# A change to a kernel

A Trainium2 kernel in Tile. Each change is traced through the code before it is run; then its result is given, and at the end why.

## The inputs

From the reference program:

~~~python
D_MODEL = 1024
BATCH = 1
SEQ = 512
DEPTH = 2
GRID_W = 64
CTX_LEN = 256
HEAD_DIM = 64
N_BRANCH = 4
BRANCH_WIDTH = D_MODEL // N_BRANCH
A_HEADS = BRANCH_WIDTH // HEAD_DIM
B_HEADS = BRANCH_WIDTH // HEAD_DIM
B_GROUPS = 2
B_STATE = 128
B_CONV = 5
C_HEADS = BRANCH_WIDTH // HEAD_DIM
NA_WIN_R = 8
NA_WIN_C = 16
NA_QBLK = 16
NA_KSPAN = 32
D_HEADS = BRANCH_WIDTH // HEAD_DIM
D_KV_HEADS = 2
D_KV_WIDTH = D_KV_HEADS * HEAD_DIM
Q_BLOCK = 128
ROPE_BASE = 10000.0
SCAN_CHUNK = 64
LN_EPS = 1e-6
FFN_HIDDEN = -(-8 * D_MODEL // (3 * 256)) * 256
SSD_CONV_CH = BRANCH_WIDTH + 2 * B_GROUPS * B_STATE
IN_SPLITS = ((BRANCH_WIDTH,) * 5
             + (BRANCH_WIDTH, SSD_CONV_CH, B_HEADS, B_HEADS)
             + (BRANCH_WIDTH,) * 3
             + (BRANCH_WIDTH, D_KV_WIDTH, D_KV_WIDTH)
             + (N_BRANCH * D_MODEL,))
IN_COLS = sum(IN_SPLITS)
IN_OFFSETS = [int(o) for o in np.cumsum(IN_SPLITS)[:-1]]
DEEPNORM_ALPHA = (2.0 * DEPTH) ** 0.25
~~~

The reference program's inputs, by name, type and shape:

~~~text
x: float32 [1, 512, 1024]
c: float32 [1, 1024]
ctx: float32 [1, 256, 1024]
c_ctx: float32 [1024]
ada_w: float32 [2, 1024, 6144]
ada_b: float32 [2, 6144]
w_in: float32 [2, 1024, 7688]
hgrn_lb: float32 [2, 2, 256]
hgrn_norm: float32 [2, 256]
ssd_conv_w: float32 [2, 5, 768]
ssd_conv_b: float32 [2, 768]
ssd_dt_bias: float32 [2, 2, 4]
ssd_a_log: float32 [2, 2, 4]
ssd_d: float32 [2, 4]
ssd_norm: float32 [2, 256]
na_rpb: float32 [2, 4, 15, 31]
q_norm: float32 [2, 64]
k_norm: float32 [2, 64]
w_branch: float32 [2, 4, 256, 1024]
w_out: float32 [2, 1024, 1024]
ln1_g: float32 [2, 1024]
ln1_b: float32 [2, 1024]
ffn_w_up: float32 [2, 1024, 5632]
ffn_w_down: float32 [2, 2816, 1024]
ln2_g: float32 [2, 1024]
ln2_b: float32 [2, 1024]
~~~

## The kernel

This version passes the check below. Parts that the changes do not touch are left out, as marked.

~~~python
import math
from contextlib import ExitStack
import numpy as np
import concourse.bass as bass
import concourse.tile as tile
from concourse import mybir
from concourse._compat import with_exitstack
from concourse.masks import make_identity
F32 = mybir.dt.float32
F32R = mybir.dt.float32r
U8 = mybir.dt.uint8
I32 = mybir.dt.int32
AF = mybir.ActivationFunctionType
ALU = mybir.AluOpType
AX = mybir.AxisListType
PSUM = bass.MemoryType.PSUM
DRAM = bass.MemoryType.DRAM
P = 128
D = 1024
KT = D // P
NL = 512
NC_ = 256
NT = NL + NC_
TI = NT // P
DEPTH = 2
NP = (4, 2, 3)
FILL0 = (9, 3, 1, 0, 1, 1)
FILL1 = (12, 2, 1, 0, 1, 1)
GRID_W = 64
HID = 2816
IN_COLS = 7688
ALPHA = (2.0 * DEPTH) ** 0.25
EPS = 1e-6
NEG = -1.0e30
O_AQ, O_AFF, O_AFB, O_AV, O_AG = 0, 256, 512, 768, 1024
O_BZ, O_BX, O_DT = 1280, 1536, 2304
O_CQ, O_CK, O_CV = 2312, 2568, 2824
O_DQ, O_DK, O_GATE = 3080, 3336, 3592
_c2 = -(0.5 ** (1 / 3))
_c1 = (-_c2 / 2) ** (1 / 3)
RS = (-((_c1 / 2) ** (1 / 3)), _c1, _c2)
RS_GUESS = float(1597463007 + math.log2(-RS[0]) * 2 ** 23 - 2 ** 31)
LEVELS = (64, 32, 16, 8, 4, 2, 1)
def host_constants():
# ... lines 45 to 56 left out
    tri[:, 5] = ((i[:, None] // 64) == (i[None, :] // 64)) / 64.0
    t = np.arange(NL)
    inv = (np.float32(10000.0) ** (-np.arange(16, dtype=np.float32) / np.float32(16))).astype(np.float32)
    ang = np.stack([(t // GRID_W).astype(np.float32)[:, None] * inv,
                    (t % GRID_W).astype(np.float32)[:, None] * inv], 1)
    rope = np.stack([np.cos(ang), np.sin(ang)], 1).astype(np.float32)
    rope = rope.reshape(NL // P, P, 2, 2, 16).transpose(1, 0, 2, 3, 4)
    colmask = np.zeros((16, 8, 3, 32), np.float32)
    for n, (c0, k0) in enumerate(((0, 0), (16, 8), (48, 32))):
        win0 = np.clip(c0 + np.arange(16) - 8, 0, GRID_W - 16)[:, None]
        kc = k0 + np.arange(32)[None, :]
        inw = (kc >= win0) & (kc < win0 + 16)
        colmask[:, :, n, :] = np.where(inw, np.float32(0), np.float32(NEG))[:, None, :]
# ... lines 70 to 73 left out
def block_kernel(ctx, tc, t, out, dbg=None):
    nc = tc.nc
    dbg = dbg or {}
    cur = [""]
    def mark(label):
        cur[0] = label
        dbg.get("mark", lambda label: None)(label)
    kp = ctx.enter_context(tc.tile_pool(name="kp", bufs=1))
    wt = ctx.enter_context(tc.tile_pool(name="wt", bufs=1))
    sm = ctx.enter_context(tc.tile_pool(name="sm", bufs=2))
    ps = ctx.enter_context(tc.tile_pool(name="ps", bufs=1, space=PSUM))
    dr = ctx.enter_context(tc.tile_pool(name="dr", bufs=1, space=DRAM))
    uid = [0]
    def nm(s):
        uid[0] += 1
        return f"{s}_{uid[0]}"
    def pm():
        return ps.tile([P, 512], F32, tag="pm", name=nm("pm"), bufs=2)
    def pl():
        return ps.tile([P, 512], F32, tag="pl", name=nm("pl"), bufs=2)
    def pq():
        return ps.tile([P, 512], F32, tag="pq", name=nm("pq"), bufs=3)
    pw_n = [0]
    def pw():
        pw_n[0] += 1
        return pl() if pw_n[0] % 2 else pq()
    def pacc():
        return ps.tile([P, 512], F32, tag="po", name=nm("po"), bufs=1)
    mm = nc.tensor.matmul
    ident = kp.tile([P, P], F32, name="ident")
    make_identity(nc, ident)
    masks = kp.tile([P, 6, 64], U8, name="masks")
    tri = kp.tile([P, 6, P], F32, name="tri")
    rope = kp.tile([P, NL // P, 2, 2, 16], F32, name="rope")
    colmask = kp.tile([P, 3, 32], F32, name="colmask")
    U, LGT, LGE, ULT, ONES, OBLK = (tri[:, n, :] for n in range(6))
    eps = kp.tile([P, 1], F32, name="eps")
    nc.vector.memset(eps, EPS)
    eps4 = kp.tile([P, 1], F32, name="eps4")
    nc.vector.memset(eps4, 4.0 * EPS)
    mhalf = kp.tile([P, 1], F32, name="mhalf")
    nc.vector.memset(mhalf, -0.5)
    NV = 60 + 12 + 4 + 4 + 8
    vec = kp.tile([P, NV], F32, name="vec")
    def load_constants(mf, vrow):
        nc.sync.dma_start(mf[:, :384], t["c_masks"].rearrange("p n s -> p (n s)"))
        nc.vector.tensor_copy(masks.rearrange("p n s -> p (n s)"), mf[:, :384])
        nc.sync.dma_start(tri, t["c_tri"])
        nc.sync.dma_start(rope, t["c_rope"])
        nc.sync.dma_start(colmask, t["c_colmask"])
        nc.vector.memset(vrow, 0.0)
        nc.sync.dma_start(vrow[0:60, :], t["ssd_conv_w"].rearrange("l j (c p) -> (l j c) p", p=P))
        nc.sync.dma_start(vrow[60:72, :], t["ssd_conv_b"].rearrange("l (c p) -> (l c) p", p=P))
        nc.sync.dma_start(vrow[72:76, :], t["hgrn_norm"].rearrange("l (c p) -> (l c) p", p=P))
        nc.sync.dma_start(vrow[76:80, :], t["ssd_norm"].rearrange("l (c p) -> (l c) p", p=P))
        nc.sync.dma_start(vrow[80:88, :], t["hgrn_lb"].rearrange("d l (c p) -> (d l c) p", p=P))
        pv = pm()
        nc.tensor.transpose(pv[:, :P], vrow, ident)
        nc.vector.tensor_copy(vec, pv[:, :NV])
    def convw(l, j, c):
        n = (l * 5 + j) * 6 + c
        return vec[:, n:n + 1]
    def convb(l, c):
        return vec[:, 60 + l * 6 + c:61 + l * 6 + c]
    def hnorm(l, c):
        return vec[:, 72 + l * 2 + c:73 + l * 2 + c]
    def snorm(l, c):
        return vec[:, 76 + l * 2 + c:77 + l * 2 + c]
    lbc = kp.tile([P, 3, 4], F32, name="lbc")
    def lower_bounds():
        e = sm.tile([P, 2, 2, 2], F32, tag="lb1", name=nm("lb1"))
        m = sm.tile([P, 2, 2], F32, tag="lb2", name=nm("lb2"))
        v = vec[:, 80:88].rearrange("p (d l c) -> p d l c", d=2, l=2)
        nc.vector.tensor_tensor(m, v[:, :, 0, :], v[:, :, 1, :], op=ALU.max)
        for l in range(2):
            nc.vector.tensor_tensor(e[:, :, l, :], v[:, :, l, :], m, op=ALU.subtract)
        nc.scalar.activation(e, e, AF.Exp)
        s = sm.tile([P, 2, 2], F32, tag="lb3", name=nm("lb3"))
        nc.vector.tensor_tensor(s, e[:, :, 0, :], e[:, :, 1, :], op=ALU.add)
        nc.vector.reciprocal(s, s)
        f = sm.tile([P, 2, 2], F32, tag="lb4", name=nm("lb4"))
        nc.vector.tensor_tensor(f, e[:, :, 1, :], s, op=ALU.mult)
        f2 = f.rearrange("p d c -> p (d c)")
        nc.vector.tensor_scalar(lbc[:, 0, :], f2, -1.0, 1.0, op0=ALU.mult, op1=ALU.add)
        nc.vector.tensor_scalar(lbc[:, 1, :], f2, 1.0, -1.0, op0=ALU.mult, op1=ALU.add)
        nc.vector.tensor_scalar(lbc[:, 2, :], f2, 1.0, 1e-18, op0=ALU.mult, op1=ALU.add)
    tiny = kp.tile([P, 1], F32, name="tiny")
    nc.vector.memset(tiny, 1e-18)
    WN = 1056
    def wload(src, a, b):
        wf = wt.tile([P, WN], F32, tag="wf", name=nm("wf"), bufs=2)
        wh = wt.tile([P, WN], F32R, tag="wh", name=nm("wh"), bufs=4)
        wl = wt.tile([P, WN], F32R, tag="wl", name=nm("wl"), bufs=4)
        n = 0
        for s in (src if isinstance(src, list) else [src]):
            k = s.shape[-1]
            nc.sync.dma_start(wf[:, :a * b].rearrange("p (a b) -> p a b", a=a)[:, :, n:n + k], s)
            n += k
        assert n == b
        nc.gpsimd.tensor_scalar(wh[:, :a * b], wf[:, :a * b], 1.0, 0.0, op0=ALU.mult, op1=ALU.add)
        nc.vector.tensor_tensor(wl[:, :a * b], wf[:, :a * b], wh[:, :a * b].bitcast(F32), op=ALU.subtract)
        return (wh[:, :a * b].rearrange("p (a b) -> p a b", a=a),
                wl[:, :a * b].rearrange("p (a b) -> p a b", a=a))
    def wchunk(w, cols, r0=0, nk=8):
        b = sum(n for _, n in cols)
        res = []
        for k0 in range(0, nk, 4):
            a = min(4, nk - k0)
            rows = w[r0 + k0 * P:r0 + (k0 + a) * P, :]
            src = [rows[:, c0:c0 + n].rearrange("(k p) c -> p k c", p=P) for c0, n in cols]
            h_, l_ = wload(src, a, b)
            for k in range(a):
                res.append((h_[:, k, :], l_[:, k, :]))
        pieces(ahead["n"], ahead["lim"])
        return res
    def mm3(po, lhs, rhs):
        n = len(lhs)
        for k in range(n):
            (ah, al), (bh, bl) = lhs[k], rhs[k]
            mm(po, ah, bh, start=(k == 0), stop=False)
            mm(po, ah, bl, start=False, stop=False)
            mm(po, al, bh, start=False, stop=(k == n - 1))
    CG = (0, NC_)
    LG = (NC_, NT)
    class H:
        def __init__(self, tl, nk):
            self.t = tl
            self.nk = nk
        def sl(self, c0, c1, k0=0, nk=None):
            nk = nk or self.nk
            return [(self.t[:, 0, k, c0:c1], self.t[:, 1, k, c0:c1]) for k in range(k0, k0 + nk)]
    def new_h(pool):
        return H(pool.tile([P, 2, KT, NT], F32R, tag="h", name=nm("h"), bufs=1), KT)
    def cm(W, col, h, groups, ps_=None):
        w = [(a[:, col:col + P], b[:, col:col + P]) for a, b in W]
        for g in groups:
            po = (ps_ or pl)()[:, :g[1] - g[0]]
            mm3(po, w, h.sl(*g))
            yield po, g
    def tm(W, col, n, h, i):
        po = pl()[:, :n]
        mm3(po, h.sl(i * P, (i + 1) * P), [(a[:, col:col + n], b[:, col:col + n]) for a, b in W])
        return po
    cT = kp.tile([P, KT, 16, 2], F32, name="cT")
    modc = {v: kp.tile([P, DEPTH, KT, 2], F32, name=f"modc{v}") for v in (0, 1, 3, 4)}
    garow = kp.tile([P, 256], F32, name="garow")
    def load_c(tp):
        cv = tp.tile([16, P], F32, name="cv")
        nc.sync.dma_start(cv[0:8, :], t["c"].rearrange("o (k p) -> (o k) p", p=P))
        nc.sync.dma_start(cv[8:16, :], t["c_ctx"].rearrange("(k p) -> k p", p=P))
        cs = tp.tile([16, P], F32, name="cs")
        nc.scalar.activation(cs, cv, AF.Silu)
        pv = pm()
        nc.tensor.transpose(pv[:, :16], cs, ident[:16, :16])
        nc.vector.tensor_copy(cT, pv[:, :16].rearrange("p (s k) -> p k s", s=2).unsqueeze(2).to_broadcast([P, KT, 16, 2]))
    ahead = {"todo": [(l, v) for l in range(DEPTH) for v in range(6)][2:], "gen": None, "n": 0, "lim": (0, 0), "w": None, "b": None}
    def ada(l, v):
        po = pacc()[:, :256]
        ab = ahead["b"]()
        for k in range(KT):
            mark(f'ada{v}')
            wf = ahead["w"]()
            nc.sync.dma_start(wf, t["ada_w"][l, k * P:(k + 1) * P, v * D:(v + 1) * D])
            if k == 0:
                for j in range(4):
                    c0 = v * D + j * 256
                    nc.scalar.dma_start(ab[32 * j:32 * j + 32, :], t["ada_b"][l:l + 1, c0:c0 + 256].broadcast_to([32, 256]))
            for j in range(4):
                mm(po[32 * j:32 * j + 32, :], cT[:, k].rearrange("p r s -> p (r s)"),
# ... lines 243 to 256 left out
    def pieces(n, until=(DEPTH, 0)):
        was = cur[0]
        while n > 0:
            if not ahead["todo"] or ahead["todo"][0] >= until:
                return
            if ahead["gen"] is None:
                ahead["gen"] = ada(*ahead["todo"][0])
            if next(ahead["gen"], 0) == 0:
                ahead["gen"] = None
                ahead["todo"].pop(0)
            else:
                n -= 1
            mark(was)
    def ada_to(l, v):
        pieces(10 ** 6, (l, v))
        if ahead["gen"] is not None:
            l, v = ahead["todo"][0]
            pieces(10 ** 6, (l, v + 1))
    def ada_tiles(w, b):
        ada_to(0, 0)
        ahead.update(w=w, b=b)
    def ada_w():
        return wt.tile([P, WN], F32, tag="wf", name=nm("wa"), bufs=2)[:, :D]
    def shift_scale(l, which):
        b, a = (modc[0], modc[1]) if which == 1 else (modc[3], modc[4])
        return (lambda k, s: a[:, l, k, s:s + 1], lambda k, s: b[:, l, k, s:s + 1])
    def gate_row(pool, l, which, s):
        g = pool.tile([P, D], F32, tag=f"grow{s}", name=nm("grow"), bufs=1)
        row = garow
        for hf in range(2):
            po = pm()
            for j in range(2):
                q = 32 * (2 * hf + j) + s
                mm(po[:, j * 256:(j + 1) * 256], ident[:, q:q + 1].to_broadcast([P, P]), row, start=True, stop=True)
            nc.scalar.copy(g[:, hf * 512:(hf + 1) * 512], po)
        return g
    def rsqrt(z, v, q):
        V = nc.vector
        V.tensor_scalar(z.bitcast(I32), v.bitcast(I32), -0.5, RS_GUESS, op0=ALU.mult, op1=ALU.add)
        one = z.shape[-1] == 1
        for c in RS:
            if one:
                V.scalar_tensor_tensor(q, z, v, z, op0=ALU.mult, op1=ALU.mult)
            else:
                V.tensor_tensor(q, z, z, op=ALU.mult)
                V.tensor_tensor(q, q, v, op=ALU.mult)
            V.scalar_tensor_tensor(z, q, -3.0 * c * c, z, op0=ALU.add, op1=ALU.mult)
    def rsqrt1(z, v):
        nc.gpsimd.tensor_tensor(z, v, mhalf, op=ALU.pow)
    def ln_stats(src, st=None):
        if st is None:
            st = sm.tile([P, 2, 6], F32, tag="st", name=nm("st"))
            for hf in range(2):
                nc.vector.bn_stats(st[:, hf, :], src[:, hf * 512:(hf + 1) * 512])
        mv = sm.tile([P, 5], F32, tag="mv", name=nm("mv"))
        nc.vector.bn_aggr(mv[:, 0:2], st)
        nc.vector.tensor_scalar(mv[:, 2:3], mv[:, 1:2], EPS, None, op0=ALU.add)
        rsqrt1(mv[:, 3:4], mv[:, 2:3])
        return mv[:, 0:1], mv[:, 3:4]
    def ln_apply(dst, src):
        m, rs = ln_stats(src)
        nb = sm.tile([P, 1], F32, tag="nb", name=nm("nb"))
        nc.vector.scalar_tensor_tensor(nb, m, -1.0, rs, op0=ALU.mult, op1=ALU.mult)
        nc.scalar.activation(dst, src, AF.Identity, scale=rs, bias=nb)
    def modulate(tp, h, i, xhs, fs, nd=0):
        s = 1 if i < 2 else 0
        for k2 in range(0, KT, 2):
            hf = tp.tile([P, 2, 2 * P], F32, tag="hf", name=nm("hf"), bufs=2)
# ... lines 325 to 329 left out
            for m in range(2):
                k = k2 + m
                if (k * nd) % 8 < nd:
                    nc.vector.tensor_scalar(hf[:, m], po[:, m], fs[0](k, s), fs[1](k, s), op0=ALU.mult, op1=ALU.add)
                else:
                    nc.scalar.activation(hf[:, m], po[:, m], AF.Identity, scale=fs[0](k, s), bias=fs[1](k, s))
            hi = h.t[:, 0, k2:k2 + 2, i * P:(i + 2) * P]
            nc.gpsimd.tensor_scalar(hi, hf, 1.0, 0.0, op0=ALU.mult, op1=ALU.add)
            nc.vector.tensor_tensor(h.t[:, 1, k2:k2 + 2, i * P:(i + 2) * P], hf, hi.bitcast(F32), op=ALU.subtract)
    def dump(name, ap):
        if name in dbg:
            nc.sync.dma_start(dbg[name], ap)
    def bcast_dram(ap1, n):
        return ap1.broadcast_to([P, n])
    def mixing(l, h, hpool, W0):
        last = l == DEPTH - 1
        w_in = t["w_in"][l]
        both = [CG, LG]
        qg = [LG] if last else both
        i0 = 2 if last else 0
        qtiles = list(range(i0, TI))
        a0 = 2 * i0
        with tc.tile_pool(name=f"mx{l}", bufs=1, reuse_waits="tile") as mp:
            GB = 1552
            def g6(name, dt=F32):
                return mp.tile([P, GB], dt, tag="g", name=nm(name), bufs=12)
            def s2(shape):
                n = int(np.prod(shape[1:]))
                tl = mp.tile([P, 512], F32, tag="s", name=nm("s"), bufs=11)[:, :n]
                if len(shape) == 2:
                    return tl
                names = ["a", "b", "c", "d"][:len(shape) - 1]
                return tl.rearrange(f"p ({' '.join(names)}) -> p {' '.join(names)}", **dict(zip(names, shape[1:])))
            def small(shape, name, dt=F32, bufs=2):
                return mp.tile(shape, dt, tag=name, name=nm(name), bufs=bufs)
            def tu(tl):
                return tl[:, :1536].rearrange("p (i u s) -> p i u s", i=6, u=2)
            def au(tl):
                return tl[:, :1536].rearrange("p (a s) -> p a s", a=12)
            def tiles_of(tl, g, u):
                return tu(tl)[:, g[0] // P:g[1] // P, u, :]
            def t3(ap):
                return ap.rearrange("p (i s) -> p i s", s=P)
            outs = {}
            def new_out(n):
                hi = g6(f"bo{n}h", F32R)
                lo = g6(f"bo{n}l", F32R)
                outs[n] = [x[:, :1536].rearrange("p (u s) -> p u s", u=2) for x in (hi, lo)]
                return outs[n]
            def hgrn_cols():
                mark("hgrn_cols")
                q, kf, kb, v = (g6(n) for n in ("aq", "akf", "akb", "av"))
                W = W0[0]
                W1 = W0[1]
                if l == 0:
                    for n, po in enumerate(W0[2]):
                        nc.scalar.activation(tiles_of((q, kf)[n // 2], LG, n % 2), t3(po), (AF.Copy, AF.Sigmoid)[n // 2])
                else:
                    acc = [pl(), pl(), pq(), pq()]
                    for g0 in (0, 256):
                        for n, po in enumerate(acc):
                            w = [(a[:, n % 2 * P:(n % 2 + 1) * P], b[:, n % 2 * P:(n % 2 + 1) * P]) for a, b in W0[n // 2]]
                            mm3(po[:, g0:g0 + 256], w, h.sl(NC_ + g0, NC_ + g0 + 256))
                    for n, po in enumerate(acc):
                        nc.scalar.activation(tiles_of((q, kf)[n // 2], LG, n % 2), t3(po), (AF.Copy, AF.Sigmoid)[n // 2])
                for g in [CG]:
                    for W_, tl, f in ((W, q, AF.Copy), (W1, kf, AF.Sigmoid)):
                        if l == 0 or tl is kf:
                            for u in range(2):
                                for po, _ in cm(W_, u * P, h, [g]):
                                    nc.scalar.activation(tiles_of(tl, g, u), t3(po), f)
                W = wchunk(w_in, [(O_AFB, 256)])
                for u in range(2):
                    for po, g in cm(W, u * P, h, both):
                        nc.scalar.activation(tiles_of(kb, g, u), t3(po), AF.Sigmoid)
                dtr = small([P, 2, TI, 4], "dtr", bufs=1)
                W = wchunk(w_in, [(O_AV, 256), (O_DT, 8)])
                for i in range(TI):
                    po = tm(W, 0, 264, h, i)
                    nc.scalar.copy(v[:, i * 256:(i + 1) * 256], po[:, :256])
                    nc.scalar.copy(dtr[:, :, i, :], po[:, 256:264].rearrange("p (d h) -> p d h", d=2))
                return q, kf, kb, v, dtr
            def hgrn_gate():
                mark("hgrn_gate")
                sp = dr.tile([2, P, NT], F32, tag=f"asp{l}", name=f"asp{l}")
                W = wchunk(w_in, [(O_AG, 256)])
                for u in range(2):
                    st = mp.tile([P, NT], F32, tag="gs", name=nm("ag"), bufs=2)
                    for po, g in cm(W, u * P, h, qg):
                        sg = st[:, g[0]:g[1]]
                        nc.scalar.activation(sg, po, AF.Tanh, scale=0.5)
                        nc.vector.scalar_tensor_tensor(sg, sg, 1.0, po, op0=ALU.add, op1=ALU.mult)
                    nc.scalar.dma_start(sp[u, :, qg[0][0]:], st[:, qg[0][0]:])
                return sp
            def hgrn(q, kf, kb, v):
# ... lines 425 to 427 left out
                for d, tl in ((0, kf), (1, kb)):
                    gl = g6("agl")[:, :1548].rearrange("p (a s) -> p a s", a=12)
                    B = g6("aB")[:, :1548].rearrange("p (a s) -> p a s", a=12)
# ... lines 431 to 449 left out
                S = []
# ... lines 451 to 487 left out
                for i2 in range(i0, TI, 2):
# ... lines 489 to 491 left out
                    def scores(pr, k_, q_, off=0):
                        for a in range(4):
                            for b in range(2):
                                kb_, qb_ = slice(b * 64, b * 64 + 64), slice((b ^ off) * 64, (b ^ off) * 64 + 64)
                                for hh in range(2):
                                    sl = slice(hh * 64, hh * 64 + 64)
                                    mm(pr[hh][kb_, a * 64:(a + 1) * 64], k_[sl, a, kb_], q_[sl, a, qb_], start=True, stop=True)
                        return [x[:, :256].rearrange("p (a s) -> p a s", a=4) for x in pr]
                    def block(x, b, off=0):
                        return x[b * 64:b * 64 + 64, :, (b ^ off) * 64:(b ^ off) * 64 + 64]
                    for li, hlf in enumerate(LEVELS):
                        E = [s2([P, 4, P]) for _ in range(2)]
                        nb = 64 // hlf
                        def vw(ap):
                            return ap.rearrange("p a (n w s) -> p a n w s", w=2, s=hlf)
# ... lines 507 to 580 left out
            def split_out(ob, u, src, ia):
                hi, lo = (x[:, u, ia * P:].rearrange("p (i s) -> p i s", s=P) for x in ob)
                nc.gpsimd.tensor_scalar(hi, src, 1.0, 0.0, op0=ALU.mult, op1=ALU.add)
                nc.vector.tensor_tensor(lo, src, hi.bitcast(F32), op=ALU.subtract)
            def ssd_cols():
                mark("ssd_cols")
                res = []
                RW = 776
                for n in range(3):
                    W = wchunk(w_in, [(O_BX + n * 256, 256)])
# ... lines 591 to 611 left out
            def ssd_gate():
                mark("ssd_gate")
                z = g6("bz")
                W = wchunk(w_in, [(O_BZ, 256)])
                for i in qtiles:
                    po = tm(W, 0, 256, h, i)
                    zi = z[:, i * 256:(i + 1) * 256]
                    nc.scalar.activation(zi, po, AF.Tanh, scale=0.5)
                    nc.vector.scalar_tensor_tensor(zi, zi, 1.0, po, op0=ALU.add, op1=ALU.mult)
                return z
            def tc_of(i):
                return i * P if i < 2 else 260 + (i - 2) * P
            def ssd_steps(dtr):
# ... lines 625 to 631 left out
                def dh(n):
                    return par[:, n, :].rearrange("p (d h) -> p d h", d=2).unsqueeze(2).to_broadcast(sh)
# ... lines 634 to 636 left out
                V = nc.vector
# ... lines 638 to 665 left out
            def ssd(xc, steps):
# ... lines 667 to 679 left out
                V = nc.vector
# ... lines 681 to 703 left out
                for i in qtiles:
                    c0 = tc_of(i)
                    bc4 = [P, 4, P]
                    G = [s2(bc4) for _ in range(2)]
                    M = s2(bc4)
# ... lines 709 to 760 left out
            def attend(n_out, u, i2, qk, va):
                lat = i2 >= 2
                V = nc.vector
# ... lines 764 to 787 left out
                PT = []
                for hh in both_:
# ... lines 790 to 798 left out
                    for b in range(3 if lat else 1):
# ... lines 800 to 805 left out
                        if b != 1:
                            for n, pt in list(enumerate(pts))[-2 if b else 0:]:
                                T_ = Pl[n - 1] if n else Pc.rearrange("p j s -> p (j s)")
# ... lines 809 to 819 left out
            def attend_near(n_out, u, i2, qk, va, bias):
                V = nc.vector
# ... lines 822 to 837 left out
                PT = []
                for hh in both_:
# ... lines 840 to 850 left out
                    T = []
# ... lines 852 to 868 left out
            KC = (0, 8, 24, 32)
            def na_cols():
# ... lines 871 to 879 left out
                W = wchunk(w_in, [(O_CV, 256)])
# ... lines 881 to 893 left out
                W = wchunk(w_in, [(O_CQ, 256)])
# ... lines 895 to 901 left out
                W = wchunk(w_in, [(O_CK, 256)])
# ... lines 903 to 905 left out
                return q3, k3, tiles, raw
            def na(q3, k3, vt, raw, fill):
                mark("na")
                new_out(2)
                for u in range(2):
# ... lines 911 to 916 left out
                    def bias(hh, i):
                        return tl[:, hh, (0, 1, 1, 2)[i - 2]].rearrange("p r c -> p (r c)")
                    def qk_ctx(out_, hh, i, c0, c1):
                        rows = slice(hh * 64, hh * 64 + 64)
                        mm(out_, q3[rows, u, i * P:(i + 1) * P], k3[rows, u, c0:c1], start=True, stop=True)
                    def qk_all(out_, hh, i):
                        qk_ctx(out_[:, 0:256], hh, i, 0, 256)
                    def qk_near(out_, hh, i):
                        rows = slice(hh * 64, hh * 64 + 64)
                        keys = k3[rows, u, NC_:].rearrange("p (r c) -> p r c", c=64)[:, :, KC[i - 2]:KC[i - 2] + 32]
                        mm(out_[:, 256:512], q3[rows, u, i * P:(i + 1) * P], keys, start=True, stop=True)
                    def va(hh, kt, i=None):
                        return vt[kt if i is None else 2 * i - 2 + kt][:, (2 * u + hh) * 64:(2 * u + hh + 1) * 64]
# ... lines 930 to 936 left out
            def gqa(fill, fill2):
# ... lines 938 to 946 left out
                V = nc.vector
                q4 = g6("dq4")[:, :1536].rearrange("p (i h e) -> p i h e", i=TI, h=4)
                W = wchunk(w_in, [(O_DK, 256)])
# ... lines 950 to 953 left out
                W = wchunk(w_in, [(O_DQ, 256)])
# ... lines 955 to 1006 left out
                for u in range(2):
                    def qk(out_, hh, i, c0, c1):
                        rows = slice(hh * 64, hh * 64 + 64)
                        mm(out_, qS[rows, u, i * P:(i + 1) * P], kS[rows, u, c0:c1], start=True, stop=True)
                    def va(hh, kt):
                        return v[:, kt, u * 64:u * 64 + 64]
# ... lines 1013 to 1016 left out
            gsp = dr.tile([4, 8, P, NT], F32, tag=f"gsp{l}", name=f"gsp{l}")
            glo, ghi = qg[0][0], NT
            GW = {}
            def gate_unit(n, j):
                mark('gates')
                if j % 2 == 0:
                    GW[n] = wchunk(w_in, [(O_GATE + n * 1024 + j * P, 256)])
                sg = mp.tile([P, NT], F32, tag="gs", name=nm("gs"), bufs=2)
                for po, g in cm(GW[n], (j % 2) * P, h, qg):
                    nc.scalar.activation(sg[:, g[0]:g[1]], po, AF.Tanh, scale=0.5)
                nc.scalar.dma_start(gsp[n, j, :, glo:ghi], sg[:, glo:ghi])
            units = [(n, j) for n in range(4) for j in range(8)]
            FILL = (FILL0, FILL1)[l]
            def fill(k=1):
                for _ in range(k):
                    if units:
                        gate_unit(*units.pop(0))
            ada_tiles(ada_w, lambda: mp.tile([P, 256], F32, tag="ab", name=nm("ab"), bufs=2))
# ... lines 1035 to 1058 left out
            for jp in range(4):
                W = wchunk(wb, [(jp * 256, 256)])
                for jj in range(2):
                    j = jp * 2 + jj
                    acc = {}
                    for n2 in range(2):
                        sg = g6("gld")[:, :1536].rearrange("p (n s) -> p n s", n=2)
                        nc.sync.dma_start(sg[:, :, glo:ghi], gsp[2 * n2:2 * n2 + 2, j, :, glo:ghi].rearrange("n p s -> p n s"))
                        for n in (2 * n2, 2 * n2 + 1):
                            w = [(a[:, jj * P:(jj + 1) * P], b[:, jj * P:(jj + 1) * P]) for a, b in W[2 * n:2 * n + 2]]
                            for g in qg:
                                po = (pl if g is CG else pq)()[:, :g[1] - g[0]]
                                mm3(po, w, [(outs[n][0][:, k, g[0]:g[1]], outs[n][1][:, k, g[0]:g[1]]) for k in range(2)])
                                tq = s2([P, g[1] - g[0]])
                                nc.vector.scalar_tensor_tensor(tq, sg[:, n % 2, g[0]:g[1]], 1.0, po, op0=ALU.add, op1=ALU.mult)
                                if g in acc:
                                    (nc.vector if g is CG else nc.gpsimd).tensor_tensor(tq, tq, acc[g], op=ALU.add)
                                acc[g] = tq
                    for g in qg:
                        hi = y.t[:, 0, j, g[0]:g[1]]
                        nc.scalar.activation(hi, acc[g], AF.Copy, scale=0.5)
                        nc.vector.scalar_tensor_tensor(y.t[:, 1, j, g[0]:g[1]], acc[g], 0.5, hi.bitcast(F32), op0=ALU.mult, op1=ALU.subtract)
        return y
    def to_tokens(pool, l, which, X, W_of, lhs_of, nk, tiles_, first, final, grows, fin, following):
        def part(t_, W, q):
            mark('w_out' if which == 1 else 'down')
            po = pw()[:, :256]
            mm3(po, lhs_of(t_), W)
            g = grows[1 if t_ < 2 else 0]
            cs = slice(q * 256, (q + 1) * 256)
            tmp = pool.tile([P, 256], F32, tag="tmp", name=nm("tmpo"), bufs=2)
            nc.vector.tensor_tensor(tmp, po, g[:, cs], op=ALU.mult)
            if first and not (final and q > 1):
                nc.vector.scalar_tensor_tensor(X[t_][:, cs], X[t_][:, cs], ALPHA, tmp, op0=ALU.mult, op1=ALU.add)
            else:
                nc.gpsimd.tensor_tensor(X[t_][:, cs], X[t_][:, cs], tmp, op=ALU.add)
            if final:
                nc.vector.bn_stats(st[t_][:, q, :], X[t_][:, cs])
        st = {t_: sm.tile([P, 4, 6], F32, tag="st4", name=nm("st4"), bufs=TI) for t_ in tiles_} if final else None
        for q in range(2 if final else 4):
            W = W_of(q)
            for t_ in tiles_:
                part(t_, W, q)
                if first and final and q == 1:
                    nc.scalar.activation(X[t_][:, 512:], X[t_][:, 512:], AF.Copy, scale=ALPHA)
        if final:
            W2, W3 = W_of(2), W_of(3)
            Wn = []
            for t_ in tiles_:
                if t_ not in tiles_[-2:]:
                    part(t_, W2, 2)
                elif t_ == tiles_[-2]:
# ... lines 1111 to 1123 left out
    hg = tc.tile_pool(name="h0", bufs=1, reuse_waits="tile")
    hpool = hg.__enter__()
    h = new_h(hpool)
    with tc.tile_pool(name="st", bufs=1, reuse_waits="tile") as tp:
        load_c(tp)
        def load_x(i):
            x0 = tp.tile([P, D], F32, tag="x0", name=nm("x0"), bufs=TI)
            src = t["ctx"][0, i * P:(i + 1) * P, :] if i < 2 else t["x"][0, (i - 2) * P:(i - 1) * P, :]
            nc.sync.dma_start(x0, src)
            return x0
        def load_a(q):
            A = {}
            for k4 in range(2):
                for v in range(2):
                    A[v, k4] = tp.tile([P, 4, 256], F32, tag="wa", name=nm("wa"), bufs=10)
                    nc.sync.dma_start(A[v, k4], t["ada_w"][0, k4 * 512:(k4 + 1) * 512, v * D + q * 256:v * D + (q + 1) * 256]
                                      .rearrange("(k p) c -> p k c", p=P))
            return A
        fs = shift_scale(0, 1)
        ab = tp.tile([P, 4, P], F32, name="ab0")
# ... lines 1144 to 1147 left out
        w_in = t["w_in"][0]
        def wpart(c0, k0):
            a, b = wload([w_in[k0 * P:(k0 + 4) * P, c0:c0 + 256].rearrange("(k p) c -> p k c", p=P)], 4, 256)
            return [(a[:, k, :], b[:, k, :]) for k in range(4)]
        def mod_vectors(q):
            mark("ada0")
            pa = pacc()
            for k in range(KT):
                for v in range(2):
                    for m in range(2):
                        r = slice(64 * v + 32 * m, 64 * v + 32 * m + 32)
                        mm(pa[r, :P], cT[:, k].rearrange("p r s -> p (r s)"), A[q][v, k // 4][:, k % 4, m * P:(m + 1) * P],
                           start=(k == 0), stop=(k == KT - 1))
            mo = tp.tile([P, P], F32, tag="mo", name=nm("mo"), bufs=2)
# ... lines 1162 to 1166 left out
        def mod_latent(q):
            for k in (2 * q, 2 * q + 1):
                po = pm()
                for i in range(4):
                    nc.tensor.transpose(po[:, i * P:(i + 1) * P], x0s[i + 2][:, k * P:(k + 1) * P], ident)
                hf = tp.tile([P, NL], F32, tag="hfl", name=nm("hf"), bufs=4)
                nc.scalar.activation(hf, po, AF.Identity, scale=fs[0](k, 0), bias=fs[1](k, 0))
                hi = h.t[:, 0, k, NC_:]
                nc.gpsimd.tensor_scalar(hi, hf, 1.0, 0.0, op0=ALU.mult, op1=ALU.add)
                nc.vector.tensor_tensor(h.t[:, 1, k, NC_:], hf, hi.bitcast(F32), op=ALU.subtract)
        def mod_context(q):
            po = pm()
            hf = tp.tile([P, NL], F32, tag="hfl", name=nm("hf"), bufs=4)
            hf, po = (x.rearrange("p (k s) -> p k s", k=2) for x in (hf, po))
            for kk in range(2):
                k = 2 * q + kk
                for i in range(2):
                    nc.tensor.transpose(po[:, kk, i * P:(i + 1) * P], x0s[i][:, k * P:(k + 1) * P], ident)
                if kk:
                    nc.scalar.activation(hf[:, kk], po[:, kk], AF.Identity, scale=fs[0](k, 1), bias=fs[1](k, 1))
                else:
                    nc.vector.tensor_scalar(hf[:, kk], po[:, kk], fs[0](k, 1), fs[1](k, 1), op0=ALU.mult, op1=ALU.add)
            hi = h.t[:, 0, 2 * q:2 * q + 2, :NC_]
            nc.gpsimd.tensor_scalar(hi, hf, 1.0, 0.0, op0=ALU.mult, op1=ALU.add)
            nc.vector.tensor_tensor(h.t[:, 1, 2 * q:2 * q + 2, :NC_], hf, hi.bitcast(F32), op=ALU.subtract)
        def products(q):
            mark("hgrn_cols")
            for k in (2 * q, 2 * q + 1):
                for n in range(4):
                    (wh, wl), c = W0[n // 2][k], (n % 2) * P
                    hh, hl = h.t[:, 0, k, NC_:], h.t[:, 1, k, NC_:]
                    mm(acc[n], wh[:, c:c + P], hh, start=(k == 0), stop=False)
                    mm(acc[n], wh[:, c:c + P], hl, start=False, stop=False)
                    mm(acc[n], wl[:, c:c + P], hh, start=False, stop=(k == KT - 1))
        x0s = {i: load_x(i) for i in range(2, TI)}
        A = [load_a(0)]
# ... lines 1203 to 1226 left out
    xdram = dr.tile([NL, D], F32, tag="xd", name="xdram")
    for l in range(DEPTH):
        last = l == DEPTH - 1
        tiles_ = [2, 3, 4, 5] if last else [2, 3, 4, 5, 0, 1]
        if f"h{l}" in dbg:
            nc.sync.dma_start(dbg[f"h{l}"], h.t[:, 0].bitcast(F32))
        y = mixing(l, h, hpool, Wn if l else W0)
        if f"y{l}" in dbg:
            nc.sync.dma_start(dbg[f"y{l}"][:, :, min(tiles_) * P:], y.t[:, 0, :, min(tiles_) * P:].bitcast(F32))
        with tc.tile_pool(name=f"ff{l}", bufs=1, reuse_waits="tile") as fp:
            if last:
                h2 = new_h(fp)
            else:
                hg2 = tc.tile_pool(name=f"h{l + 1}", bufs=1, side="right", reuse_waits="tile")
                hpool2 = hg2.__enter__()
                h2 = new_h(hpool2)
            fs2 = shift_scale(l, 2)
            X = {}
            for i in tiles_:
                X[i] = fp.tile([P, D], F32, tag=f"x{i}", name=nm("x"))
                if l == 0:
                    src = t["ctx"][0, i * P:(i + 1) * P, :] if i < 2 else t["x"][0, (i - 2) * P:(i - 1) * P, :]
                else:
                    src = xdram[(i - 2) * P:(i - 1) * P, :]
                nc.sync.dma_start(X[i], src)
            def rows_of(w):
                gr = fp.tile([P, D], F32, tag="lng", name=nm("lng"), bufs=1)
                br = fp.tile([P, D], F32, tag="lnb", name=nm("lnb"), bufs=1)
                nc.scalar.dma_start(gr, bcast_dram(t[f"ln{w}_g"][l:l + 1, :], D))
                nc.scalar.dma_start(br, bcast_dram(t[f"ln{w}_b"][l:l + 1, :], D))
                return gr, br
            def post(t_, gr, br, st, total=None):
                m, rs = ln_stats(X[t_], st)
                nc.vector.scalar_tensor_tensor(X[t_], X[t_], m, gr, op0=ALU.subtract, op1=ALU.mult)
                nc.vector.scalar_tensor_tensor(X[t_], X[t_], rs, br, op0=ALU.mult, op1=ALU.add, accum_out=total)
            xhs = []
            def norm_mod(t_, hdst, f, z):
                V = nc.vector
                xh = fp.tile([P, D], F32, tag="u", name=nm("xh"), bufs=2)
                V.tensor_scalar(z[:, 1:2], z[:, 0:1], -1.0 / D, None, op0=ALU.mult)
                nc.scalar.activation(xh, X[t_], AF.Square, bias=z[:, 1:2], accum_out=z[:, 2:3])
                nc.gpsimd.tensor_scalar(z[:, 2:3], z[:, 2:3], 1.0 / D, EPS, op0=ALU.mult, op1=ALU.add)
                rsqrt1(z[:, 3:4], z[:, 2:3])
                nc.gpsimd.tensor_tensor(z[:, 4:5], z[:, 1:2], z[:, 3:4], op=ALU.mult)
                nc.scalar.activation(xh, X[t_], AF.Identity, scale=z[:, 3:4], bias=z[:, 4:5])
                xhs.append(xh)
                if len(xhs) == 2:
                    modulate(fp, hdst, t_ - 1, xhs, f, 4 if t_ in tiles_[-2:] else 0)
                    xhs.clear()
            ada_tiles(ada_w, lambda: fp.tile([P, 256], F32, tag="ab", name=nm("ab"), bufs=1))
            gr, br = rows_of(1)
            grows = [gate_row(fp, l, 1, s) if not (last and s == 1) else None for s in range(2)]
            def fin1(t_, st):
                mark('fin1')
                z = sm.tile([P, 5], F32, tag="z", name=nm("z"))
                post(t_, gr, br, st, z[:, 0:1])
                dump(f"pn{l}_{t_}", X[t_])
                norm_mod(t_, h2, fs2, z)
            def w_up(n):
                return wchunk(t["ffn_w_up"][l], [(n * P, P), (HID + n * P, P)])
            Wn = to_tokens(fp, l, 1, X, lambda q: wchunk(t["w_out"][l], [(q * 256, 256)]),
                           lambda t_: y.sl(t_ * P, (t_ + 1) * P), KT, tiles_, True, True, grows, fin1, w_up)
            ada_to(l + 1, 0)
            ahead.update(n=NP[2], lim=(l + 1, 2))
            gr, br = rows_of(2)
            grows = [gate_row(fp, l, 2, s) if not (last and s == 1) else None for s in range(2)]
            groups = [LG] if last else [LG, CG]
            parts = [(0, 8), (8, 7), (15, 7)]
            hn = None
            for pi_, (k0, nk) in enumerate(parts):
                a = new_h(hpool)
                mark('up')
                Wu, ut = {}, {}
                def up(kk, gs_):
                    if kk not in Wu:
                        Wu[kk] = w_up(k0 + kk) if pi_ or kk > 1 else Wn[kk]
                        ut[kk] = fp.tile([P, D], F32, tag="u", name=nm("sg"), bufs=2)
                    sg = {}
                    for po, g in cm(Wu[kk], 0, h2, gs_, pw):
                        sg[g] = ut[kk][:, g[0]:g[1]]
                        nc.scalar.activation(sg[g], po, AF.Silu)
                    for po, g in cm(Wu[kk], P, h2, gs_, pw):
                        nc.vector.tensor_tensor(sg[g], po, sg[g], op=ALU.mult)
                        hi = a.t[:, 0, kk, g[0]:g[1]]
                        nc.scalar.copy(hi, sg[g])
                        nc.vector.tensor_tensor(a.t[:, 1, kk, g[0]:g[1]], sg[g], hi.bitcast(F32), op=ALU.subtract)
                if pi_ == 0:
                    for g in ((NC_, 512), (512, NT)) + (() if last else (CG,)):
                        up(0, [g])
                        up(1, [g])
                for kk in range(0 if pi_ else 2, nk):
                    up(kk, groups)
                if not last and pi_ == 1:
                    ada_to(l + 1, 2)
                    fsn = shift_scale(l + 1, 1)
                if pi_ == 1:
                    ahead["n"] = 0
                final = pi_ == 2
                if final and not last:
                    hn_box = []
                def fin2(t_, st):
                    mark('fin2')
                    z = None if last else sm.tile([P, 5], F32, tag="z", name=nm("z"))
                    post(t_, gr, br, st, None if last else z[:, 0:1])
                    if last:
                        nc.sync.dma_start(out[0, (t_ - 2) * P:(t_ - 1) * P, :], X[t_])
                    else:
                        if t_ >= 2:
                            nc.sync.dma_start(xdram[(t_ - 2) * P:(t_ - 1) * P, :], X[t_])
                        if not hn_box:
                            hn_box.append(new_h(hpool2))
                        norm_mod(t_, hn_box[0], fsn, z)
                Wn = to_tokens(fp, l, 2, X, lambda q: wchunk(t["ffn_w_down"][l], [(q * 256, 256)], r0=k0 * P, nk=nk),
                               lambda t_: a.sl(t_ * P, (t_ + 1) * P, 0, nk), nk, tiles_, pi_ == 0, final, grows, fin2,
                               lambda n: None if last else wchunk(t["w_in"][l + 1], [((O_AQ, O_AFF)[n], 256)]))
        hg.__exit__(None, None, None)
        if not last:
            h, hg, hpool = hn_box[0], hg2, hpool2
_INS = ['x', 'c', 'ctx', 'c_ctx', 'ada_w', 'ada_b', 'w_in', 'hgrn_lb', 'hgrn_norm', 'ssd_conv_w', 'ssd_conv_b',
        'ssd_dt_bias', 'ssd_a_log', 'ssd_d', 'ssd_norm', 'q_norm', 'k_norm', 'w_branch', 'w_out', 'ln1_g', 'ln1_b',
        'ffn_w_up', 'ffn_w_down', 'ln2_g', 'ln2_b']
_OUTS = [((1, 512, 1024), 'float32')]
def host_arrays(inputs):
    a = {n: np.ascontiguousarray(inputs[n]) for n in _INS}
    a["rpb_pad"] = np.pad(np.ascontiguousarray(inputs["na_rpb"].transpose(0, 2, 3, 1)).reshape(-1), 64)
    a.update(host_constants())
    return a
def kernel(**inputs):
    import concourse.bacc as _bacc
    from concourse.bass_utils import run_bass_kernel_spmd as _run
    nc = _bacc.Bacc("TRN2", target_bir_lowering=False, num_devices=1)
    host = host_arrays(inputs)
    arrays, args = {}, {}
    for name, a in host.items():
        arrays[f"in_{name}_dram"] = a
        args[name] = nc.dram_tensor(f"in_{name}_dram", a.shape, mybir.dt.from_np(a.dtype), kind="ExternalInput").ap()
    shape, dtype = _OUTS[0]
    o = nc.dram_tensor("out_0_dram", shape, mybir.dt.from_np(np.dtype(dtype)), kind="ExternalOutput").ap()
    with tile.TileContext(nc, schedule_with_timeline_sim=True) as tc:
        block_kernel(tc, args, o)
    r = _run(nc, [arrays], core_ids=[0])
    return r.results[0]["out_0_dram"]
~~~

## The check

Each version is built for the chip and then run in the instruction-level simulator with its race detector on. The run must end, and the outputs must be finite and agree with the reference within bounds. A version can fail by a data race, a semaphore race, a deadlock, NaN or inf, wrong values, a read of memory that it has not written, or a refusal by the build. The simulator fills memory that was never written with NaN and refuses most reads of bytes that still belong to an earlier tile. Tile gives a tile its slot at its first write; tiles of one tag take their slots in the order in which the code first writes them, while other ready work may be reordered; a deadlock over slots is found when the kernel is built.

## Change 1, to the kernel above

~~~diff
--- before.py
+++ after.py
@@ -186,13 +186,75 @@
                 res.append((h_[:, k, :], l_[:, k, :]))
         pieces(ahead["n"], ahead["lim"])
         return res
-    def mm3(po, lhs, rhs):
+    def mm3(po, lhs, rhs, first=True):
         n = len(lhs)
         for k in range(n):
             (ah, al), (bh, bl) = lhs[k], rhs[k]
-            mm(po, ah, bh, start=(k == 0), stop=False)
+            mm(po, ah, bh, start=(first and k == 0), stop=False)
             mm(po, ah, bl, start=False, stop=False)
             mm(po, al, bh, start=False, stop=(k == n - 1))
+    pair = {"n": 0}
+    def split(x, hi_on):
+        if pair["n"] % 2 == 0:
+            pair["h"] = wt.tile([P, WN], F32R, tag="wh", name=nm("wh"), bufs=4)
+            pair["l"] = wt.tile([P, WN], F32R, tag="wl", name=nm("wl"), bufs=4)
+        c = 512 * (pair["n"] % 2)
+        pair["n"] += 1
+        hi, lo = (pair[q][:, c:c + 512].rearrange("p (k c) -> p k c", k=4) for q in "hl")
+        if hi_on is nc.scalar:
+            nc.scalar.copy(hi, x)
+        else:
+            hi_on.tensor_scalar(hi, x, 1.0, 0.0, op0=ALU.mult, op1=ALU.add)
+        nc.vector.tensor_tensor(lo, x, hi.bitcast(F32), op=ALU.subtract)
+        return [(hi[:, k], lo[:, k]) for k in range(4)]
+    def t_sums(f, B, T):
+        V = nc.vector
+        for q, x in zip((11, 12, 22, 21), f):
+            (nc.gpsimd if q in (11, 21) else V).tensor_tensor(x, B[q][0].bitcast(F32), B[q][1].bitcast(F32), op=ALU.add)
+        f11, f12, f22, f21 = f
+        def put(n, x):
+            nc.scalar.copy(T[n][0], x)
+            V.tensor_tensor(T[n][1], x, T[n][0].bitcast(F32), op=ALU.subtract)
+        V.tensor_tensor(f11, f12, f11, op=ALU.subtract)
+        put(1, f11)
+        V.tensor_tensor(f12, f22, f12, op=ALU.subtract)
+        V.tensor_tensor(f22, f22, f11, op=ALU.subtract)
+        put(2, f22)
+        V.tensor_tensor(f21, f22, f21, op=ALU.subtract)
+        put(4, f21)
+        put(3, f12)
+    def seven(raw, F, cp, out_):
+        V, G, A = nc.vector, nc.gpsimd, nc.scalar
+        n = cp[0].shape[-1]
+        a11, a12, a21, a22 = (raw[:, 4 * k:4 * k + 4, m * P:(m + 1) * P] for m in range(2) for k in range(2))
+        p1, u2, u3, p5 = cp
+        X, Y, Z, W = (pw()[:, :n] for _ in range(4))
+        L1 = split(a11, G)
+        mm3(X, L1, F["11"])
+        A.copy(p1, X)
+        L22 = split(a22, G)
+        V.tensor_tensor(a22, a21, a22, op=ALU.add)
+        L = split(a22, A)
+        mm3(Y, L, F["t1"])
+        A.copy(p5, Y)
+        G.tensor_tensor(a21, a11, a21, op=ALU.subtract)
+        V.tensor_tensor(a11, a22, a11, op=ALU.subtract)
+        L = split(a11, A)
+        mm3(X, L, F["t2"], False)
+        A.copy(u2, X)
+        mm3(Z, L22, F["t4"])
+        L = split(a21, A)
+        mm3(X, L, F["t3"], False)
+        A.copy(u3, X)
+        L = split(a12, G)
+        mm3(W, L, F["21"])
+        G.tensor_tensor(out_[3], u3, p5, op=ALU.add)
+        V.tensor_tensor(out_[2], u3, Z, op=ALU.subtract)
+        V.tensor_tensor(out_[0], p1, W, op=ALU.add)
+        G.tensor_tensor(a12, a12, a11, op=ALU.subtract)
+        L = split(a12, A)
+        mm3(Y, L, F["22"], False)
+        V.tensor_tensor(out_[1], u2, Y, op=ALU.add)
     CG = (0, NC_)
     LG = (NC_, NT)
     class H:
@@ -1291,10 +1353,44 @@
             gr, br = rows_of(2)
             grows = [gate_row(fp, l, 2, s) if not (last and s == 1) else None for s in range(2)]
             groups = [LG] if last else [LG, CG]
-            parts = [(0, 8), (8, 7), (15, 7)]
+            parts = [(0, 8), (8, 8), (16, 6)] if last else [(0, 8), (8, 7), (15, 7)]
             hn = None
+            F = {}
+            def up2(kk):
+                if not F:
+                    Nl = NL // 2
+                    cols = (slice(NC_, NC_ + Nl), slice(NC_ + Nl, NT))
+                    B = {10 * k + n: [h2.t[:, q, 4 * k - 4:4 * k, cols[n - 1]] for q in range(2)] for k in (1, 2) for n in (1, 2)}
+                    T = {n: [x.t[:, q, k:k + 4, :NC_] for q in range(2)] for n, (x, k) in zip((1, 2, 3, 4), ((h2, 0), (h2, 4), (a, 0), (a, 4)))}
+                    f = [fp.tile([P, 2048], F32, tag="wx", name=nm("wx"), bufs=WX)[:, c:c + 1024] for _ in range(2) for c in (0, 1024)]
+                    t_sums([x.rearrange("p (k s) -> p k s", k=4) for x in f], B, T)
+                    for name, x in [(str(q), B[q]) for q in (11, 21, 22)] + [(f"t{n}", T[n]) for n in T]:
+                        F[name] = [(x[0][:, k], x[1][:, k]) for k in range(4)]
+                sg = fp.tile([P, D], F32, tag="u", name=nm("sg"), bufs=2)
+                o4 = sg.rearrange("p (q s) -> p q s", q=4)
+                for gu in range(2):
+                    c0 = gu * HID + (k0 + kk) * P
+                    raw = fp.tile([P, 2048], F32, tag="wx", name=nm("wx"), bufs=WX).rearrange("p (k c) -> p k c", k=8)
+                    for k in (0, 4):
+                        nc.sync.dma_start(raw[:, k:k + 4], t["ffn_w_up"][l, k * P:(k + 4) * P, c0:c0 + 256].rearrange("(k p) c -> p k c", p=P))
+                    cm_ = [fp.tile([P, 2, 2 * P], F32, tag="hf", name=nm("cp"), bufs=2) for _ in range(2)]
+                    cp = [x[:, q] for x in cm_ for q in range(2)]
+                    seven(raw, F, cp, cp if gu else [o4[:, q] for q in range(4)])
+                    for m in range(2):
+                        s_, c_ = o4[:, 2 * m:2 * m + 2], cm_[m]
+                        if not gu:
+                            nc.scalar.activation(s_, s_, AF.Silu)
+                        else:
+                            nc.gpsimd.tensor_tensor(s_, c_, s_, op=ALU.mult)
+                            s_ = s_.rearrange("p n s -> p (n s)")
+                            hi = a.t[:, 0, kk + m, NC_:]
+                            nc.scalar.copy(hi, s_)
+                            nc.vector.tensor_tensor(a.t[:, 1, kk + m, NC_:], s_, hi.bitcast(F32), op=ALU.subtract)
+            WX = 2
+            a = None
             for pi_, (k0, nk) in enumerate(parts):
-                a = new_h(hpool)
+                if a is None or not last:
+                    a = new_h(hpool)
                 mark('up')
                 Wu, ut = {}, {}
                 def up(kk, gs_):
@@ -1314,8 +1410,12 @@
                     for g in ((NC_, 512), (512, NT)) + (() if last else (CG,)):
                         up(0, [g])
                         up(1, [g])
-                for kk in range(0 if pi_ else 2, nk):
-                    up(kk, groups)
+                if last:
+                    for kk in range(0 if pi_ else 2, nk, 2):
+                        up2(kk)
+                else:
+                    for kk in range(0 if pi_ else 2, nk):
+                        up(kk, groups)
                 if not last and pi_ == 1:
                     ada_to(l + 1, 2)
                     fsn = shift_scale(l + 1, 1)
~~~

### Trace

1. The diff, hunk by hunk.
- `mm3` gains `first=True`, which changes only the start flag of k = 0.
- `split` writes halves (columns 0 or 512) of `wh`/`wl` tiles from `wt`, 4 slots each.
- `t_sums` takes four scratch operands `f`, four B blocks and four T blocks.
- `seven` takes four PSUM tiles from `pw()` (tags `pl`, `pq`), the raw weights, and four `cp` buffers.
- `parts` becomes (0,8),(8,8),(16,6) in the last layer.
- `up2` uses tag `wx` (`bufs=WX`, WX = 2, 8192 B each), tag `u` (2) and tag `hf` (2), plus the :256 columns of `h2.t` and `a.t`.
- `a` is allocated once in the last layer, and the up loop there steps by 2 with `up2`.

2. Algebra of `t_sums`. With f = (B11, B12, B22, B21), the lines give f11 = B12-B11 (T1), f12 = B22-B12 (T3), f22 = B22-T1 (T2) and f21 = T2-B21 (T4). The `put` numbers 1, 2, 4, 3 match.

3. Algebra of `seven`. The comprehension gives a11 = (m0,k0), a12 = (m0,k1), a21 = (m1,k0), a22 = (m1,k1).
- X = A11·B11, copied to p1. S1 = a21+a22 replaces a22 after `L22 = split(a22, G)` has read it.
- Y = S1·T1. a21 = A11-A21 (S3). a11 = S1-A11 (S2).
- X + S2·T2 = U2, then X + S3·T3 = U3. Z = A22·T4. W = A12·B21.
- out3 = U3+P5, out2 = U3-Z, out0 = P1+W. a12 = A12-S2 (S4), Y = P5+S4·B22, out1 = U2+Y.
These are the four blocks of the product. With `out_ = cp` (gu = 1), p5 is overwritten by out3, then u3 by out2. The u3 read of `out_[3]` precedes its overwrite, so the aliasing is correct.

4. PSUM accumulation after a stop. Does `mm3(X, L, F["t2"], False)` add onto X? The Trainium skill's PSUM page says `last_mm` has no observable effect and that a matmul without `first_mm` adds where the bit is set. X has a bank to itself, its bits were set by the first group on the same 256 columns, and the scalar copy between leaves the bits alone. It adds. Each vector instruction has one PSUM input, and no GpSimd instruction has one.

5. Slots of `pl`/`pq` in `seven`. Four `pw()` calls alternate, so X and Z share one tag and Y and W the other. First writes come as X, Y, Z, W, which is the allocation order per tag. The next call's X needs the old X, whose last read is `A.copy(u3, X)`. No cycle.

6. Slots of `wh`/`wl`. Seven splits in gu = 0 use tile0 (L1, L22), tile1 (S1, S2), tile2 (S3, A12), tile3 (S4, then the next L1). L22 keeps tile0 until Z, while only tile1 is needed before that. Fourteen splits per `up2` leave `pair["n"]` even, so no half-used tile stays open over a `wchunk`. The columns end at 1024, below 1056.

7. T's storage. `h2.t[..., :NC_]` in the last layer: `modulate` is called with `t_ - 1` = 2 and 4, so it writes columns 256 to 767. The down product reads `a.sl(t_*P, ...)` with t_ ≥ 2, also from 256 on. Columns 0 to 255 are free in both. T3 and T4 stay valid across parts because `if a is None or not last` allocates `a` once.

8. Coverage of the hidden width. Part 0: `up(0)`, `up(1)`, then up2(2), (4), (6). Part 1: 0, 2, 4, 6. Part 2: 0, 2, 4. That is 22 blocks of 128 = 2816. The last gate columns start at (16+4)·128 = 2560 and end at 2816.

9. Space in the last feed-forward. h1 49152; h2 49152; X 16384; lng and lnb 8192; grow0 4096; ab 1024; u 8192; hf 4096; tmp 2048; wx 16384: 158720. `wt`: 10·4224 = 42240. `kp`: about 8480. `sm`: about 1150. Total about 210590 B against about 208 KiB. The printed tiles fit with some 2200 B to spare; tiles in the omitted lines are not counted.

10. Slots of `wx`. How many tiles does `f` hold? The line is `f = [fp.tile([P, 2048], F32, tag="wx", name=nm("wx"), bufs=WX)[:, c:c + 1024] for _ in range(2) for c in (0, 1024)]`. The element expression, the `fp.tile` call included, is evaluated for each pair (_, c): (0,0), (0,1024), (1,0), (1,1024). That is four calls and four distinct tiles, each used by one half only. It is not two tiles sliced in two. By contrast, `cm_` is built first and sliced in a second comprehension, which gives two tiles. `WX = 2` is bound before the first call, so the tag has two slots.

11. Running the first `up2(2)` of the last layer with these four tiles, in `t_sums`:
- q = 11: GpSimd writes f11, tile 1, slot 0.
- q = 12: Vector writes f12, tile 2, slot 1.
- q = 22: Vector writes f22, tile 3. This is its first write, and it needs slot 0 or 1.
- q = 21: GpSimd writes f21, tile 4, the same need.
When does slot 0 come free? f11's last accessor is `V.tensor_tensor(f22, f22, f11, op=ALU.subtract)`, which reads the f22 that tile 3 has yet to receive. Slot 1: f12's accessors are `V.tensor_tensor(f12, f22, f12, ...)` and then both instructions of `put(3, f12)`, which also need f22. So tile 3's first write waits for a release that depends on tile 3's own data.

12. Can reordering escape it? First writes of one tag follow code order, so f11 and f12 take the two slots. The data edges from f22 to the last reads of f11 and f12 are true dependences. Other ready work holds no `wx` slot: `raw` is created after `t_sums`. No schedule breaks the cycle.

13. Remaining places. `cm_` takes both `hf` slots: p1 writes the first tile and p5 the second, in allocation order, and both are released before the next `gu` needs them. `sg` on tag `u` follows the two `ut` tiles, which finish with `up(1, ...)`. The raw loads would rotate safely through two `wx` slots if reached.

14. Weighing. Algebra, PSUM bits, T storage, coverage and the other tags hold. The printed space sum fits, with a thin margin. The fault of steps 10 and 11 is certain on every schedule: four simultaneously live tiles on a two-slot tag, in code that the last layer always builds. The forecast is a slot deadlock found while the kernel is built.

Verdict before the run: it deadlocks (chance of passing: 4 in 100).

### Result

The version deadlocked.

~~~text
DeadlockException: Deadlock detected!
Tile wf_2953_21908 (needed by I-21911, InstDMACopy from kernel.py::170) is waiting for a slot of tag 'wf' of pool 'wt' (bufs=2); all of that tag's slots are held by wf_2939_21784, wf_2942_21790.
Tile wx_2850_20983 (needed by I-20987, InstTensorTensor from kernel.py::213) is waiting for a slot of tag 'wx' of pool 'ff1' (bufs=2); all of that tag's slots are held by wx_2848_20981, wx_2849_20982.
If the tiles on a line above must be live at the same time, raise bufs= for their tag or give some of them another tag.
  line 1465, in kernel: with tile.TileContext(nc, schedule_with_timeline_sim=True) as tc:
~~~

## Trying a fix

Steps 10 and 11 found this fault. The refused wx_2850_20983 (I-20987, line 213) is tile 3, f22; the holders wx_2848_20981 and wx_2849_20982 are f11 and f12. The wf line is likely the pile-up behind it. Two sliced tiles suffice; more slots would exceed step 9's space.

~~~diff
--- before.py
+++ after.py
@@ -1363,5 +1363,6 @@
                     B = {10 * k + n: [h2.t[:, q, 4 * k - 4:4 * k, cols[n - 1]] for q in range(2)] for k in (1, 2) for n in (1, 2)}
                     T = {n: [x.t[:, q, k:k + 4, :NC_] for q in range(2)] for n, (x, k) in zip((1, 2, 3, 4), ((h2, 0), (h2, 4), (a, 0), (a, 4)))}
-                    f = [fp.tile([P, 2048], F32, tag="wx", name=nm("wx"), bufs=WX)[:, c:c + 1024] for _ in range(2) for c in (0, 1024)]
+                    wx = [fp.tile([P, 2048], F32, tag="wx", name=nm("wx"), bufs=WX) for _ in range(2)]
+                    f = [x[:, c:c + 1024] for x in wx for c in (0, 1024)]
                     t_sums([x.rearrange("p (k s) -> p k s", k=4) for x in f], B, T)
                     for name, x in [(str(q), B[q]) for q in (11, 21, 22)] + [(f"t{n}", T[n]) for n in T]:
~~~

f11 and f12 now share the first tile, f22 and f21 the second, so two slots hold all four operands. The first raw tile waits only for the release of one of these two tiles, whose last uses need no raw data. The slot count and space total are unchanged. What remains is whatever the deadlock hid: the accuracy of the seven-product scheme. It looks likely to hold. Chance of passing: 85 in 100.

The patched version stopped with an error in the simulator.

~~~text
RuntimeError: I-21050: start=False matmul into pl_2854_21005 outside an open accumulation group in that PSUM bank (none started, already stopped, or the data belongs to another group): missing start=True?
~~~

### A second try, on top of the first

The slot deadlock is gone, and a fault it hid now shows; step 4 passed it. Counting names from wx_2848: two wx tiles, sg 2850, raw 2851, two cp tiles, then X as pl_2854. `mm3(X, L1, F["11"])` ends its group with stop=True at k = 3. `mm3(X, L, F["t2"], False)` then begins with start=False, which the simulator refuses as already stopped. The t3 product on X and the "22" product on Y repeat the slip; the change's `first=False` set it off. Each product needs a group of its own, with the sums made outside PSUM. Leaving groups open would also serve on the chip, but X would be read inside an open group. P5 must join u2 before `out_[3]` overwrites p5 when `out_` is `cp`.

~~~diff
--- before.py
+++ after.py
@@ -187,9 +187,9 @@
         pieces(ahead["n"], ahead["lim"])
         return res
-    def mm3(po, lhs, rhs, first=True):
+    def mm3(po, lhs, rhs):
         n = len(lhs)
         for k in range(n):
             (ah, al), (bh, bl) = lhs[k], rhs[k]
-            mm(po, ah, bh, start=(first and k == 0), stop=False)
+            mm(po, ah, bh, start=(k == 0), stop=False)
             mm(po, ah, bl, start=False, stop=False)
             mm(po, al, bh, start=False, stop=(k == n - 1))
@@ -241,10 +241,11 @@
         V.tensor_tensor(a11, a22, a11, op=ALU.subtract)
         L = split(a11, A)
-        mm3(X, L, F["t2"], False)
-        A.copy(u2, X)
+        mm3(X, L, F["t2"])
+        V.tensor_tensor(u2, p1, X, op=ALU.add)
         mm3(Z, L22, F["t4"])
         L = split(a21, A)
-        mm3(X, L, F["t3"], False)
-        A.copy(u3, X)
+        mm3(X, L, F["t3"])
+        V.tensor_tensor(u3, u2, X, op=ALU.add)
+        V.tensor_tensor(u2, u2, p5, op=ALU.add)
         L = split(a12, G)
         mm3(W, L, F["21"])
@@ -254,5 +255,5 @@
         G.tensor_tensor(a12, a12, a11, op=ALU.subtract)
         L = split(a12, A)
-        mm3(Y, L, F["22"], False)
+        mm3(Y, L, F["22"])
         V.tensor_tensor(out_[1], u2, Y, op=ALU.add)
     CG = (0, NC_)
~~~

Every `mm3` call now opens and closes its own group, so no start=False matmul meets a stopped one. The sums stay p1+P6, then +P7, and P1+P6+P5 before Y is added; each Vector instruction has one PSUM input. No tile is added, so slots and space are unchanged. The aliasing holds because u2 takes p5 before `out_[3]` is written. The remaining risk is the accuracy bound or a fault past the stopping point. Chance of passing: 88 in 100.

The patched version passed the check.

The first patch cures the deadlock and the second cures the refused group for the check; the patched version was not run on a chip. It gives up accumulation onto X and Y in PSUM, and adds Vector sums.

"Each product needs a group of its own" is too strong: the message asks for an open group. "Leaving groups open would also serve" was tested by no run. "One PSUM input" should read at most one: the add of p5 has none.

## Why change 1 failed

The deciding rule for the deadlock comes from the check's text: a tile gets its slot at its first write, in code order per tag. A tile must therefore not need a slot while the last uses of all the tag's holders wait, directly or through other work, on that tile's own first write. The kernel before the change passes the check, so it has no such wait.

The second fault falls under a rule that the simulator's message gives: a matmul with start=False, issued as `mm3` issues it, must go into an accumulation group that is open in its bank. A group closed by stop=True is not open, whatever its bits still hold. Before the change, `mm3` started a group at k = 0 in every call, which kept it within that rule.

On the chip, by the PSUM rule that step 4 cites, the stop has no observable effect and such a matmul adds where the bits are set. The second patch therefore answers the simulator's rule, not a fault that this rule predicts for the chip.

On a chip. The build stops while the instructions are being ordered, so no program exists and nothing reaches a chip.

The trace in hindsight. The verdict before the run was right, by the right cause. Steps 10 and 11 decided it.

Step 11 has one false list: "f12's accessors are" names three instructions. There are five: the opening add writes f12, and `V.tensor_tensor(f11, f12, f11, op=ALU.subtract)` reads it too. The finding stands, since the later three still need f22. Step 14's "four simultaneously live tiles" is one more than the data force: f21 may first be written after f11's last use. The other three still exceed two slots.

Step 4 concluded "It adds" and step 14 counted the PSUM bits as holding. The run after the first patch refused that accumulation. The step argued from the chip's bits alone and did not ask whether the simulator accepts start=False after a stop. Its "Each vector instruction has one PSUM input" should also read at most one: the sums of the raw weights have none.

The space sum in step 9 recounts to 158720 + 42240 + 8480 + 1150 = 210590. The patched version has the same tags and slots and passed, so the thin margin was enough. The pass also bears out the algebra of steps 2 and 3 within the check's bounds.

To carry over. When scratch tiles are created in a comprehension and sliced there, count how often the tile call is evaluated, then compare the tiles that must be live together with the `bufs` of their tag. When a product is added onto an earlier one in PSUM, check also that the earlier group is still open, not only that its bits are set.
